# A change to a kernel

A Trainium2 kernel in raw Bass. Each change is traced through the code before it is run; then its result is given, and at the end why.

## The inputs

From the reference program:

~~~python
D_MODEL = 1024
BATCH = 1
SEQ = 1024
DEPTH = 1
GRID_W = 64
CTX_LEN = 256
N_MIXERS = 4
D_MIX = D_MODEL
D_GROUP = D_MIX // N_MIXERS
CHUNK = 64
SHORT_CONV = 3
N_DIR = 2
EPS = 1e-6
N_MOD = 6
GLA_HEADS = 4
GLA_DK = D_GROUP // (2 * GLA_HEADS)
GLA_DV = D_GROUP // GLA_HEADS
GLA_RANK = 16
GLA_TAU = 16.0
HY_ORDER = 2
HY_EMB = 33
HY_BANDS = (HY_EMB - 1) // 2
HY_FILTER_HIDDEN = 64
HY_DECAY_TARGET = 1e-2
HY_FAST_DECAY = 0.3
HY_SLOW_DECAY = 1.5
MB_HEADS = 4
MB_HEADDIM = D_GROUP // MB_HEADS
MB_STATE = 128
MB_GROUPS = 2
MB_CONV_CH = D_GROUP + 2 * MB_GROUPS * MB_STATE
DN_HEADS = 4
DN_DK = D_GROUP // DN_HEADS
DN_DV = D_GROUP // DN_HEADS
N_EXPERTS = 16
EC_CAPACITY = 2
D_EXPERT = 1024
GLA_COLS = 2 * GLA_HEADS * GLA_DK + 2 * D_GROUP + N_DIR * GLA_RANK
HY_COLS = (HY_ORDER + 1) * D_GROUP
MB_COLS = D_GROUP + MB_CONV_CH + N_DIR * MB_HEADS
DN_COLS = 4 * D_GROUP + 2 * N_DIR * DN_HEADS
D_IN_PROJ = GLA_COLS + HY_COLS + MB_COLS + DN_COLS
F32 = jnp.float32
~~~

The reference program's inputs, by name, type and shape:

~~~text
x: float32 [1, 1024, 1024]
c: float32 [1, 1024]
ctx: float32 [1, 256, 1024]
c_ctx: float32 [1024]
w_mod: float32 [1, 1024, 6144]
b_mod: float32 [1, 6144]
norm_g: float32 [1, 4, 1024]
w_in: float32 [1, 1024, 3640]
w_out: float32 [1, 1024, 1024]
gla_w2: float32 [1, 2, 16, 128]
gla_b: float32 [1, 2, 128]
gla_norm: float32 [1, 256]
hy_conv_w: float32 [1, 3, 768]
hy_conv_b: float32 [1, 768]
hy_w1: float32 [1, 33, 64]
hy_b1: float32 [1, 64]
hy_w2: float32 [1, 64, 64]
hy_b2: float32 [1, 64]
hy_w3: float32 [1, 64, 64]
hy_b3: float32 [1, 64]
hy_w4: float32 [1, 64, 1024]
hy_freq: float32 [1, 3, 64]
hy_d: float32 [1, 2, 256]
mb_conv_w: float32 [1, 3, 768]
mb_conv_b: float32 [1, 768]
mb_a_log: float32 [1, 2, 4]
mb_dt_bias: float32 [1, 2, 4]
mb_d: float32 [1, 4]
mb_norm: float32 [1, 256]
dn_conv_w: float32 [1, 3, 768]
dn_a_log: float32 [1, 2, 4]
dn_dt_bias: float32 [1, 2, 4]
dn_norm: float32 [1, 256]
moe_router: float32 [1, 1024, 16]
moe_w_gate: float32 [1, 16, 1024, 1024]
moe_w_up: float32 [1, 16, 1024, 1024]
moe_w_down: float32 [1, 16, 1024, 1024]
~~~

## The kernel

This version passes the check below. Parts that the changes do not touch are left out, as marked.

~~~python
import math
from collections import namedtuple
from contextlib import contextmanager
import numpy as np
import concourse.bass as bass
from concourse import mybir
F32 = mybir.dt.float32
F32R = mybir.dt.float32r
U32 = mybir.dt.uint32
ACT = mybir.ActivationFunctionType
ALU = mybir.AluOpType
AX = mybir.AxisListType
P = 128
D = 1024
KD = D // P
SEQ, CTX = 1024, 256
TOK = SEQ + CTX
CT, LT = CTX // P, SEQ // P
# ... lines 19 to 23 left out
DG = 256
# ... lines 25 to 30 left out
HY0, MB0, DN0 = 800, 1568, 2600
WCOLS = 1024
NE = 16
# ... lines 34 to 37 left out
CHUNKS = ((0, 256), (256, 512), (768, 512))
PADS = (0, 257, 258, 1283)
CTX_AT, LAT_AT = 1, 259
SBUF0, SBUF_END = 16512, 229344
# ... lines 42 to 45 left out
    low = (j <= c).astype(f)
# ... lines 47 to 64 left out
        offs, at = {}, 0
# ... lines 66 to 72 left out
BT = BASE // P
# ... lines 74 to 81 left out
    taps = np.stack([np.stack([f(th * (m + at)) for at in (0, 2)]) for f in (np.cos, np.sin)]).astype(np.float32)
# ... lines 83 to 95 left out
    (tab, _), (gla_tab, _) = tables()
    half, half_t, taps, turn = dft_tables()
# ... lines 98 to 100 left out
    def __init__(self, nc, at, end=SBUF_END):
        self.nc, self.at, self.end = nc, at, end
# ... lines 103 to 139 left out
def Stage(nc, name, sems):
    if len(SPENT) > SPENT_MAX:
        nc.clear_and_free_semaphores(list(SPENT))
        nc.all_engine_barrier()
        SPENT.clear()
    if not STAGES:
        STAGES.append(nc.alloc_semaphore("stage_ended"))
    STAGES.append(name)
    named = {}
    for n in sems.split():
        n, _, ring = n.partition("*")
        got = [nc.alloc_semaphore(f"{name}_{n}{i}") for i in range(int(ring or 1))]
        SPENT.extend(got)
        named[n] = got if ring else got[0]
    block = Programs(nc, STAGES[0], 5 * (len(STAGES) - 1))
    yield namedtuple("Signals", ["block", *named])(block, *named.values())
    block.end()
class Store:
    pass
def keep_busy(nc, S, bank, count):
    for _ in range(count):
        nc.tensor.matmul(S.ps[:, bank, 0:256], S.t("ident"), S.tab[:, 0:256], start=True, stop=True)
XB, PIECE_K = 10, 2
X_WITH = ((0, 1), (2, 3), (4, 5), (6, 7), (8, 9), (), (), ())
def modulate(nc, S, A):
    with Stage(nc, "mod", f"cond silu_c tabs params rows_in padded x_in*{XB} w_in*8 ss rt xs_done tr evac_a evac_v prod "
# ... lines 166 to 170 left out
        low = Plan(nc, S.yT_at, S.hT_at)
# ... lines 172 to 270 left out
        def _(dve):
# ... lines 272 to 279 left out
            def evac(t):
                dve.wait_ge(s.tr, t + 1)
                bank = 6 * (t % 2) + 1
# ... lines 283 to 352 left out
                    nc.tensor.transpose(S.ps[:, 7, 0:72], prow[:, :], S.t("ident")[0:72, 0:72]).then_inc(s.pcols_t, 1)
# ... lines 354 to 362 left out
    src = A["w_in"][0, :, col:col + n].rearrange("(p k) n -> p k n", p=P)
# ... lines 364 to 372 left out
    def pe(self, s, pe, i):
        pass
    def act(self, s, act, i):
        pass
    def dve(self, s, dve, ch, i):
        pass
# ... lines 379 to 388 left out
def load_weights(sp, S, A, col, n):
    src = A["w_in"][0, :, col:col + n].rearrange("(p k) n -> p k n", p=P)
    for h in range(2):
# ... lines 392 to 398 stand in the diff
    lat = [not ctx or bool(b.get("latents")) for b in blocks]
# ... lines 400 to 405 stand in the diff
        cv = [plan.take(f"{name}_conv{b}", [P, 1284]) for b in range(2)]
        held = plan if act_at is None else Plan(nc, act_at)
        out = [held.take(f"{name}_act{b}", [P, TOK]) for b in range(2)]
        NB = len(blocks)
        toks = [i for i, b in enumerate(blocks) if b["tok"] is not None]
        groups = {i: ((2, 6), (6, 10)) if lat[i] else ((0, 2), (2, 6), (6, 10)) for i in toks}
        turned = {i: sum(len(groups[j]) for j in toks if j < i) + sum(n for j, n in side.extra.items() if j <= i)
                  for i in toks}
        side.first = {j: turned[j - 1] + len(groups[j - 1]) for j in side.extra}
        side.base = base
# ... lines 416 to 427 left out
        def to_tokens(pe, i):
# ... lines 429 to 433 left out
            for g, (t0, t1) in enumerate(groups[i]):
# ... lines 435 to 438 left out
                for t in range(t0, t1):
# ... lines 440 to 446 left out
                        src = dst(i)[:, t * P - tok0:(t + 1) * P - tok0]
                    last = nc.tensor.transpose(S.ps[:, 6 + n % 2, (t - t0) * P:(t - t0 + 1) * P], src,
# ... lines 449 to 468 stand in the diff
                                        ALU.subtract).then_inc(s.w_lo, 1)
        def rounded(pe, i, c, out):
            out = out.rearrange("p (a b) -> p a b", a=2)
            t0 = chunks[c][0]
# ... lines 473 to 487 stand in the diff
            if i >= 2:
                act.wait_ge(s.prod, base[i - 1])
            col = blocks[i]["col"]
            for ks in (slice(0, 4), slice(4, KD)) if i == 0 else (slice(0, KD),):
                nc.scalar.activation(ring[:, i % 2, ks, :], w[:, ks, col:col + P], ACT.Copy).then_inc(s.w_hi, 1)
        def part_low(dve, i):
            dve.wait_ge(s.w_hi, i + 2)
            if not lat[i]:
                dve.wait_ge(s.prod, base[i] + 1)
            col = blocks[i]["col"]
            nc.vector.tensor_tensor(w_low[:, :, col:col + P], w[:, :, col:col + P], ring[:, i % 2, :, :].bitcast(F32),
                                    ALU.subtract).then_inc(s.w_lo, 1)
        def partly(pe, i, cs):
            col = blocks[i]["col"]
            pairs = lambda c: S.ps[:, 3 * (i % 2) + c, :].rearrange("p (a b) -> p a b", a=2)
            high = lambda k, c: part[k][:, 2 * (chunks[c][0] - CTX) // 512:2 * (chunks[c][0] - CTX) // 512 + 2, :]
            for c in cs:
                t0 = chunks[c][0]
                for k in range(KD):
                    if k == 0 or i == 0 and k == 4:
                        pe.wait_ge(s.w_hi, i + 2 if i or k else 1)
# ... lines 509 to 511 left out
            pe.wait_ge(s.w_lo, i + 1)
            for c in cs:
                for k in range(KD):
                    last = nc.tensor.matmul(pairs(c), w_low[:, k, col:col + P], high(k, c), start=False, stop=(k == KD - 1))
                last.then_inc(s.prod, 1)
        @s.block.tensor
        def _(pe):
            if not weights:
                pe.wait_ge(S.w_ready, S.w_count)
            if not ctx or lat[0]:
                keep_busy(nc, S, 7, 3)
            def bank_free(i, c):
# ... lines 524 to 542 stand in the diff
                        for c in group:
                            bank_free(i, c)
                        partly(pe, i, group)
                if i == ahead - 1:
                    norm.pe(s, pe)
                if i >= 1 and blocks[i - 1]["tok"] is not None:
                    to_tokens(pe, i - 1)
                side.pe(s, pe, i)
            if blocks[NB - 1]["tok"] is not None:
                to_tokens(pe, NB - 1)
            if later:
                pe.wait_ge(s.evac, base[NB - 1])
                pe.wait_ge(s.tok_e, turned[toks[-1]] + len(groups[toks[-1]]))
                side.end_pe(s, pe)
# ... lines 557 to 563 stand in the diff
            norm.act(s, act)
            side.start_act(s, act)
            act.wait_ge(s.zeroed, 1)
            def finish(i):
# ... lines 568 to 572 left out
                c = cv[i % 2]
                f = ACT.Silu if b["silu"] else ACT.Identity
                if not lat[i]:
# ... lines 576 to 582 stand in the diff
                if part and ahead <= i + 1 < NB:
                    part_high(act, i + 1)
                if i >= 2:
                    act.wait_ge(s.conv_done, i - 1)
                for x, c in enumerate(mine[i]):
                    t0, n = chunks[c]
                    if i >= 1 and c == (1 if part and not lat[i] else NC - 1):
                        if not blocks[i - 1].get("plain"):
# ... lines 591 to 597 stand in the diff
                        l0 = t0 - CTX
                        r0 = l0 // GRID_W
                        if b["colmajor"]:
# ... lines 601 to 624 left out
        def _(dve):
            ch = Chain(dve, s.conv_ch)
            def copy_tokens(i):
                b = blocks[i]
                for g, (t0, t1) in enumerate(groups[i]):
                    n = turned[i] + g
                    dve.wait_ge(s.tok_t, n + 1)
                    src = S.ps[:, 6 + n % 2, 0:(t1 - t0) * P].rearrange("p (t c) -> p t c", c=P)
                    a0 = b.get("first", CT if lat[i] else 0)
# ... lines 634 to 641 stand in the diff
                norm.dve(s, dve, ch)
            else:
# ... lines 644 to 650 stand in the diff
                if i >= 1 and blocks[i - 1]["tok"] is not None:
                    copy_tokens(i - 1)
                side.copies(s, dve, i)
                if i == NB - 1:
                    side.mid_dve(s, dve)
# ... lines 656 to 671 left out
class HeadNorm:
    sems = " sil nsq red rt ntr cp"
    def __init__(self, nc, S, o, gate, weight, gate_first, out, sq, stat, colmajor, banks, extra=None,
                 ready=False):
        self.ready = ready
        self.nc, self.S, self.o, self.gate, self.gate_first, self.out = nc, S, o, gate, gate_first, out
# ... lines 678 to 686 left out
    def act_out(self, s, act):
        S = self.S
        for g in range(4):
            act.wait_ge(s.ntr, g + 1)
            kb, half = g // 2, g % 2
# ... lines 692 to 699 left out
    def dve(self, s, dve, ch, between=None):
        nc, o, sq, st, gate = self.nc, self.o, self.sq, self.st, self.gate
        n = LT * HEADS
        o4 = o[:, :, :].rearrange("p t (h v) -> p (t h) v", v=HV)
        if self.extra is not None:
            self.extra(dve, ch)
        if self.gate_first:
            dve.wait_ge(s.sil, 1)
            ch(nc.vector.tensor_tensor(o[:, :, :], o[:, :, :], gate[:, :, :], ALU.mult))
        ch(nc.vector.tensor_tensor(sq[:, :, :], o[:, :, :], o[:, :, :], ALU.mult))
        if between is not None:
            between()
        nc.vector.tensor_reduce(st[:, 0, :], sq[:, :, :].rearrange("p t (h v) -> p (t h) v", v=HV), AX.X, ALU.add
                                ).then_inc(s.red, 1)
        dve.wait_ge(s.rt, 1)
        ch(nc.vector.reciprocal(st[:, 2, :], st[:, 1, :]))
        scaled = nc.vector.tensor_tensor(o4, o4, st[:, 2, :].unsqueeze(2).to_broadcast([P, n, HV]), ALU.mult)
        if self.gate_first:
            scaled.then_inc(s.nsq, 1)
        else:
            ch(scaled)
            if not self.ready:
                dve.wait_ge(s.sil, 1)
            nc.vector.tensor_tensor(o[:, :, :], o[:, :, :], gate[:, :, :], ALU.mult).then_inc(s.nsq, 1)
    def pe(self, s, pe):
        S = self.S
        pe.wait_ge(s.nsq, 1)
        for g in range(4):
            kb, half = g // 2, g % 2
            for t in range(4):
                last = self.nc.tensor.transpose(S.ps[:, self.banks[g], t * P:(t + 1) * P],
                                                self.o[:, half * 4 + t, kb * P:(kb + 1) * P], S.t("ident"))
            last.then_inc(s.ntr, 1)
    def free(self, s, pe, bank):
        if bank in self.held:
            pe.wait_ge(s.cp, self.held.pop(bank))
# ... lines 736 to 739 left out
def gla(nc, S, A):
    plan = Plan(nc, S.stage_at)
    v = plan.take("gla_v", [P, T, DG])
    og = plan.take("gla_og", [P, LT, DG])
# ... lines 744 to 757 left out
    high = lambda k, x: h_high[k].rearrange("p a b -> p (a b)")[:, x.start - CTX:x.stop - CTX]
# ... lines 759 to 768 left out
        low = Plan(nc, S.yT_at, S.hT_at)
# ... lines 770 to 1057 left out
            ch(nc.vector.tensor_scalar(mrow[:, 0, :], mrow[:, 0, :], S.t("ident")[0:4, 1:2], None, ALU.add))
            nc.vector.tensor_tensor(mrow[:, 0, :], mrow[:, 0, :], mrow[:, 1, :], ALU.mult).then_inc(s.rows_done, 1)
    plan.at = mark
    with Stage(nc, "gla_s", "cum exps prep_v prep_p attn masked o kv s_use s_ch o_out cleared split moved chain") as s:
# ... lines 1062 to 1071 left out
        low = Plan(nc, S.yT_at, S.yT_at + 2 * SEQ * 4)
        am = [low.take(f"gla_attn{b}", [P, HEADS, P]) for b in range(2)]
        Sd = [low.take(f"gla_state{b}", [P, DG]) for b in range(4)]
        U = units()
        N = len(U)
# ... lines 1077 to 1218 left out
    first = st < T - st + 1
# ... lines 1220 to 1234 left out
        self.A = A
        self.rows = plan.take("mb_rows", [T * 8, P])
        self.nc, self.S, self.dt, self.ga, self.cu, self.eu = nc, S, dt, ga, cu, eu
# ... lines 1238 to 1242 left out
    def pe(self, s, pe, i):
        if i == 4:
            pe.wait_ge(s.sp, 1)
            gate_sums(self.nc, self.S, s, pe, self.ga, 0).then_inc(s.sums, 1)
        if i == 6:
            pe.wait_ge(s.cums, 1)
            self.nc.tensor.transpose(self.S.ps[0:T * 8, 3, 0:P], self.cu[:, 0, :, :].rearrange("p d n -> p (d n)"),
                                     self.S.t("ident")).then_inc(s.rows_t, 1)
# ... lines 1251 to 1277 left out
    def dve(self, s, dve, ch, i):
        nc, rate = self.nc, self.rate
        if i == 0:
            dtf = self.by_token(self.dt)
            nc.vector.tensor_tensor(dtf, dtf, self.S.gates[:, 1, :].unsqueeze(1).to_broadcast([P, T, 8]), ALU.add
                                    ).then_inc(s.biased, 1)
        if i == 1:
            dve.wait_ge(s.e2, 1)
            ch(nc.vector.scalar_tensor_tensor(self.flat(self.dt), self.flat(self.dt), 0.0, self.abs[:, :], ALU.max, ALU.add))
            dve.wait_ge(s.ea, 1)
            ch(nc.vector.tensor_scalar(rate[:, :], rate[:, :], -1.0, None, ALU.mult))
            nc.vector.tensor_tensor(self.by_token(self.ga), self.by_token(self.dt),
                                    rate[:, :].unsqueeze(1).to_broadcast([P, T, 8]), ALU.mult).then_inc(s.sp, 1)
        if i == 5:
            dve.wait_ge(s.ea, 2)
            nc.vector.tensor_copy(self.cu[:, :, :, :], self.sums()).then_inc(s.cums, 1)
MASKED = 1e30
def mamba(nc, S, A, norm):
# ... lines 1296 to 1317 left out
        blocks.append(dict(col=256 + b * P, tap=24 + b, step=6, bias=42 + b, silu=True, colmajor=True, cm=cm, tok=tok,
                           latents=b >= 4))
    for b in range(2):
        blocks.append(dict(col=b * P, plain=True, colmajor=True, cm=None, tok=z[:, :, b * P:(b + 1) * P], latents=True))
    project_conv(nc, S, A, "mb_c", blocks, Plan(nc, small, small + 4 * 5152), norm, gates, part=S.mb_high, ring=ring,
                 w=S.w, w_low=S.w_low, act_at=S.stage_at + 3 * T * DG * 4)
    plan.at = mark
    with Stage(nc, "mb_s", "r_in*4 ready seg masked cb at xdt xde y y_out st s_new chain") as s:
# ... lines 1326 to 1332 left out
        U = units()
        N = len(U)
# ... lines 1335 to 1479 left out
    S.mb_y = nc.alloc_sbuf_tensor_at("mb_y", [P, 2, SEQ], F32, offset=S.stage_at + T * DG * 4)
# ... lines 1481 to 1484 left out
DN_RING = 4
OG_AHEAD = 2
def row_cols(x, t, d):
    return x[:, t, d, :].unsqueeze(2).to_broadcast([P, HEADS, HV])
def deltanet(nc, S, A, norm):
# ... lines 1490 to 1494 left out
    og = plan.take("dn_og", [P, LT, DG])
# ... lines 1496 to 1509 left out
        blocks.append(dict(col=b * P, tap=48 + b, step=6, bias=None, silu=True, colmajor=False, cm=None, tok=tok,
                           latents=b < 2))
    project_conv(nc, S, A, "dn_c", blocks, Plan(nc, SBUF_END - CONV_BYTES), norm,
                 DeltaGates(nc, S, A, qt, kt, qT, kT, ga, be, bec, cu, eu, dec, og, Plan(nc, mark, SBUF_END - CONV_BYTES)),
                 part=S.dn_high, ring=nc.alloc_sbuf_tensor_at("dn_w_hi", [P, 2, KD, P], F32R, offset=work_at),
                 w=S.dn_w, w_low=S.dn_w_low)
    low = Plan(nc, S.w_at, S.stage_at)
# ... lines 1517 to 1527 left out
    ma_st = [nc.alloc_semaphore(f"dn_ma_st{i}") for i in range(DN_RING)]
    g_in = nc.alloc_semaphore("dn_gather")
    hy_w = [nc.alloc_semaphore(f"hy_w_in{j}") for j in range(4)]
    flat = lambda x: x[:, :, :].rearrange("p h c -> p (h c)")
    U = units()
    N = len(U)
    HEAD = DN_GROUP + 3
    def lat(n):
# ... lines 1536 to 1547 left out
    def stored(b, n):
        return sum(80 if m < 2 * DN_GROUP else 16 for m in range(b, n, DN_RING))
    def store_blocks(sp, n, tile, sem):
        _, st, d, _ = U[n]
        at = st // 4 * P * 1024 + blocks_at(st, d) * 1024
# ... lines 1553 to 1564 left out
        at = st // 4 * P * 1024 + blocks_at(st, d) * 1024
# ... lines 1566 to 1583 left out
    def substitute(ops, ch, first=0, end=DB - 1):
        for j in range(first, end):
# ... lines 1586 to 1588 left out
                                 bd[:, j:j + 1, 0:c].to_broadcast([P, i, c]), ALU.mult))
            last = ops.tensor_tensor(bd[:, j + 1:DB, 0:c], bd[:, j + 1:DB, 0:c], t, ALU.subtract)
            if j < end - 1:
# ... lines 1592 to 1602 stand in the diff
            eng.dma_start(flat(R[n % 5]), rows.partition_broadcast(P)).then_inc(s.r_in[n % 5], 16)
        @s.block.sync
        def _(sp):
            def store(n):
                b = n % DN_RING
                sp.wait_ge(s.mt, n + 1)
                if n < NX:
                    sp.dma_start(A["dn_ma"][n, :, 0:512], MA[b][:, 0, :, :].rearrange("p h c -> p (h c)")
                                 ).then_inc(ma_st[b], 16)
                    return
                sp.wait_ge(s.at, lat(n))
                sp.dma_start(A["dn_ma"][n], MA[b][:, :, :, :].rearrange("p a h c -> p (a h c)")).then_inc(ma_st[b], 16)
            def blocks(n):
                sp.wait_ge(s.mt, n + 1)
# ... lines 1617 to 1626 left out
                blocks(n)
                store(n)
            for n in range(HEAD, N):
# ... lines 1630 to 1635 stand in the diff
            for st in range(2):
                load_mt(sp, st)
            sp.wait_ge(s.moved, 32)
            sp.wait_ge(s.taken, 1)
            collect(sp, 1)
            sp.wait_ge(s.sub, 2)
            put_blocks(sp, 0, s.d_st)
            sp.wait_ge(s.d_st, 16)
            load_blocks(sp, 0, 0)
        @s.block.tensor
        def _(pe):
            def turn(n):
                if n < HEAD + 2:
                    pe.wait_ge(s.kb, n + 1)
# ... lines 1650 to 1657 left out
                    last = nc.tensor.transpose(S.ps[:, 6, p * P:(p + 1) * P], Kb[n % 2][:, p * P:(p + 1) * P], S.t("ident"))
# ... lines 1659 to 1665 left out
            for n in range(N):
# ... lines 1667 to 1678 left out
                last.then_inc(s.kk, 1)
# ... lines 1680 to 1683 left out
                if n >= NX:
# ... lines 1685 to 1688 left out
                    for h in range(HEADS):
                        r = slice((h % 2) * HV, (h % 2 + 1) * HV)
                        last = nc.tensor.matmul(S.ps[:, 4 + h % 2, h // 2 * P:(h // 2 + 1) * P], kT[r, h // 2, ts_],
# ... lines 1692 to 1698 stand in the diff
                _, st, d, t = U[n]
                act.wait_ge(s.r_in[n % 5], 16 * (n // 5 + 1))
# ... lines 1701 to 1704 left out
                last.then_inc(s.e0, 1)
                act.wait_ge(s.e0, n + 1)
                nc.scalar.activation(flat(R[n % 5]), flat(R[n % 5]), ACT.Exp, scale=-1.0).then_inc(s.e, 1)
                if n >= HEAD:
                    act.wait_ge(s.kbt, n + 1)
                    nc.scalar.activation(KbT[n % 2][:, :, :].rearrange("p a c -> p (a c)"), S.ps[:, 6, 0:DG], ACT.Copy
                                         ).then_inc(s.kbc_a, 1)
                for g in range(OG_AHEAD, LT):
                    if n == (0 if g == OG_AHEAD else HEAD + g - OG_AHEAD):
                        act.wait_ge(s.og, g - OG_AHEAD + 1)
                        nc.scalar.activation(og[:, g, :], S.ps[:, 7, 0:DG], ACT.Copy).then_inc(s.og_out, 1)
                if 2 <= n < N - 3:
                    act.wait_ge(s.mt, n - 1)
                    if n - 2 >= HEAD:
                        act.wait_ge(s.em_v, n - 2 - HEAD + 1)
# ... lines 1720 to 1725 stand in the diff
        @s.block.gpsimd
        def _(pool):
            pc = Chain(pool, s.pchain)
            def scaled(n):
                _, st, d, t = U[n]
                if n >= 2:
                    pool.wait_ge(s.kbt, n - 1)
                heads = lambda x: x.rearrange("p (h v) -> p h v", v=HV)
                nc.gpsimd.tensor_tensor(heads(Kb[n % 2][:, :]), heads(kt[:, t, :]), row_cols(be, t, d), ALU.mult
                                        ).then_inc(s.kb, 1)
            scaled(0)
            scaled(1)
            clear(nc.gpsimd, pc).then_inc(s.cleared, 1)
# ... lines 1739 to 1754 left out
        def _(dve):
# ... lines 1756 to 1766 left out
            def products(n):
# ... lines 1768 to 1773 left out
                if n >= NX:
# ... lines 1775 to 1777 left out
                    else:
# ... lines 1779 to 1781 left out
                        dve.wait_ge(s.em_v, n - HEAD + 1)
                    dve.wait_ge(s.qk, m + 1)
# ... lines 1784 to 1790 left out
            for n in range(HEAD, N):
                if n + 2 < N:
                    scaled(n + 2)
                products(n)
                if n == HEAD + LT - OG_AHEAD:
                    dve.wait_ge(s.og_out, LT - OG_AHEAD)
# ... lines 1797 to 1802 stand in the diff
    with Stage(nc, "dn_s", "p5 p_sb pd tb dt rhs y yc z zc dz x tr wt ws vn qo ke kv s_new av o_out zero taken sub d_st chain "
                           "pchain moved gated") as s:
# ... lines 1805 to 1863 left out
        def _(pe):
            def p5(st, d):
# ... lines 1866 to 1873 left out
                D = (B1, B2)[d][i]
# ... lines 1875 to 1878 left out
            def pd(st, d):
# ... lines 1880 to 1884 left out
                D = (B2, B1)[d][i]
# ... lines 1886 to 2134 left out
    S.norm_end, S.hy_w = og_end, hy_w
# ... lines 2136 to 2141 left out
        high, low = S.dn_high[k][:, t // 2, half], S.h_low[:, k, c0:c0 + P]
        nc.tensor.matmul(out, high, S.dn_wg_high[:, k, :], start=(k == 0), stop=False)
        nc.tensor.matmul(out, low, S.dn_wg_high[:, k, :], start=False, stop=False)
        last = nc.tensor.matmul(out, high, S.dn_wg_low[:, k, :], start=False, stop=(k == KD - 1))
    return last
class DeltaGates(Side):
# ... lines 2148 to 2150 left out
        self.nc, self.S, self.A, self.qt, self.kt, self.qT, self.kT = nc, S, A, qt, kt, qT, kT
        self.ga, self.be, self.bec, self.cu, self.eu, self.dec, self.og = ga, be, bec, cu, eu, dec, og
# ... lines 2153 to 2156 left out
        self.rows = small.take("dn_rows", [T * 8, P])
# ... lines 2158 to 2202 left out
    def dve(self, s, dve, ch, i):
        nc, eu, be, ss = self.nc, self.eu, self.be, self.ss
        if i == 1:
            dve.wait_ge(s.sums, 1)
            nc.vector.tensor_copy(self.cu[:, :, :, :], self.S.ps[:, 3, 0:240].rearrange("p (w d n) -> p w d n", w=3, d=2)
                                  ).then_inc(s.cums, 1)
            dve.wait_ge(s.g_hi, 1)
            nc.vector.tensor_tensor(self.S.dn_wg_low[:, :, :], self.S.dn_wg[:, :, :], self.S.dn_wg_high[:, :, :].bitcast(F32),
                                    ALU.subtract).then_inc(s.g_lo, 1)
        if i == 2:
            dve.wait_ge(s.kept, 32)
            ch(nc.vector.tensor_tensor(self.sq[:, :, :], self.qt[:, :, :], self.qt[:, :, :], ALU.mult))
            nc.vector.tensor_reduce(ss[:, 0, 0:LT, :].rearrange("p t h -> p (t h)"), self.heads(self.sq), AX.X, ALU.add
                                    ).then_inc(s.redq, 1)
            dve.wait_ge(s.exps, 1)
            dve.wait_ge(s.sg, 1)
            for d in range(2):
                ch(nc.vector.tensor_tensor(self.bec[:, :, d, :], eu[:, 0, d, :].rearrange("p (t h) -> p t h", h=HEADS),
                                           be[:, :, d, :], ALU.mult))
                total = eu[:, 2, d, :].rearrange("p (t a b) -> p t a b", a=2, b=2)
                ch(nc.vector.tensor_copy(self.dec[0:HV, d, :, :], total[0:HV, :, :, 0]))
                ch(nc.vector.tensor_copy(self.dec[HV:P, d, :, :], total[HV:P, :, :, 1]))
        if i == 3:
            dve.wait_ge(s.root, 1)
            self.unit_rows(ch, self.qt, 0, LT, s.qn)
            ch(self.k_squares(s, dve, ch, 0))
        if i == 4:
            self.k_squares(s, dve, ch, 1).then_inc(s.redk, 1)
            dve.wait_ge(s.root, 2)
            self.unit_rows(ch, self.kt, LT, T, s.kn)
# ... lines 2233 to 2246 left out
    def pe(self, s, pe, i):
        nc, S, ident = self.nc, self.S, self.S.t("ident")
        if i == 1:
            pe.wait_ge(s.sp, 1)
            pe.wait_ge(s.cp, 4)
            gate_sums(nc, S, s, pe, self.ga, 3).then_inc(s.sums, 1)
        if i == 2:
            pe.wait_ge(s.cums, 1)
        if i == 4:
            pe.wait_ge(s.qn, 1)
            for g in range(4):
                n = self.first[4] + g
                pe.wait_ge(s.tok_e, n - 1)
                for t in range(4):
                    last = nc.tensor.transpose(S.ps[:, 6 + n % 2, t * P:(t + 1) * P],
                                               self.qt[:, g % 2 * 4 + t, g // 2 * P:(g // 2 + 1) * P], ident)
                last.then_inc(s.tok_t, 1)
        if i == 5:
            pe.wait_ge(s.kn, 1)
            for g in range(6):
                pe.wait_ge(s.evac, self.base[5 if g < 3 else 6])
                p, t0 = g % 2, g // 2 * 4
                for t in range(t0, min(t0 + 4, T)):
                    last = nc.tensor.transpose(S.ps[:, g, (t - t0) * P:(t - t0 + 1) * P], self.kt[:, t, p * P:(p + 1) * P],
                                               ident)
                if g == 5:
                    last = nc.tensor.transpose(S.ps[0:T * 8, g, 2 * P:3 * P],
                                               self.cu[:, 0, :, :].rearrange("p d n -> p (d n)"), ident)
                last.then_inc(s.ktr, 1)
            for t in range(OG_AHEAD):
                pe.wait_ge(s.kcp, t + 1)
                if t == 0:
                    pe.wait_ge(s.g_lo, 1)
                gate_product(nc, S, S.ps[:, t, 0:DG], t).then_inc(s.og, 1)
# ... lines 2281 to 2288 left out
    def last_act(self, s, act):
        nc = self.nc
        for g in range(6):
            p, t0 = g % 2, g // 2 * 4
# ... lines 2293 to 2300 left out
class FilterLayers(Side):
    HF, EMB = 64, 33
    sems = "small lin arg sin side_ch folded ready"
    def __init__(self, nc, A, plan):
        HF, EMB = self.HF, self.EMB
        self.nc, self.A, self.at = nc, A, plan.at
        self.h = plan.take("hy_h", [2 * HF, SEQ])
        self.w4 = plan.take("hy_fw3", [2 * HF, 2 * DG])
# ... lines 2309 to 2315 left out
        self.both = self.nc.alloc_sbuf_tensor_at("hy_fw3_both", [2 * HF, 2, DG], F32, offset=self.feats_at)
        self.end = plan.at
    def load(self, s, sp):
        A, bs, fr, ws = self.A, self.bs, self.fr, self.ws
        sp.dma_start(self.feats[:, :], A["feats"]).then_inc(s.small, 16)
        for r in range(2):
            rows = slice(r * self.HF, (r + 1) * self.HF)
# ... lines 2323 to 2329 left out
    def pe(self, s, pe, i):
        if i % 2 or i > 4:
            return
        if i == 0:
            pe.wait_ge(s.small, 21 * 16)
        else:
            pe.wait_ge(s.sin, i // 2)
        rhs = self.feats if i == 0 else self.h
        for c in range(2):
            last = self.nc.tensor.matmul(self.ps[:, 2 + 3 * c, :], self.ws[i // 2][:, :, :].rearrange("k r c -> k (r c)"),
                                         rhs[0:self.EMB if i == 0 else self.HF, c * 512:(c + 1) * 512],
                                         start=True, stop=True)
        last.then_inc(s.lin, 1)
    def rows(self, q):
        return slice(q * self.HF, (q + 1) * self.HF)
    def taps(self, n):
        bank = 6 - 2 * (n % 2)
        for q in range(2):
            r, lt = self.rows(q), self.order[n]
            last = self.nc.tensor.matmul(self.ps[:, bank + q, :], self.h[r, lt * P:(lt + 1) * P],
                                         self.both[r, :, :].rearrange("p d c -> p (d c)"), start=True, stop=True)
        return last
    def end_pe(self, s, pe):
        pe.wait_ge(s.sin, 3)
        pe.wait_ge(s.folded, 2)
        for q in range(2):
            self.nc.tensor.matmul(self.ps[0:1, q, 0:DG], self.h[self.rows(q), 0:1], self.w4[self.rows(q), 0:DG],
                                  start=True, stop=True)
        self.taps(0).then_inc(s.ready, 1)
        pe.wait_ge(s.ready, 1)
    def act(self, s, act, i):
        if i % 2 or i > 4:
# ... lines 2362 to 2364 left out
    def dve(self, s, dve, ch, i):
        if i % 2 or i > 4:
            return
        i //= 2
        nc, arg, rnd = self.nc, self.arg, self.rnd
        TWO_PI = 2.0 * math.pi
        MAGIC = 12582912.0
        dve.wait_ge(s.lin, i + 1)
        if i == 0:
            w4 = self.w4
            for d, op in enumerate((ALU.add, ALU.subtract)):
                nc.vector.tensor_tensor(self.both[:, d, :], w4[:, 0:DG], w4[:, DG:2 * DG], op).then_inc(s.folded, 1)
        for c in range(2):
            ch(nc.vector.tensor_scalar(arg[:, c * 512:(c + 1) * 512], self.ps[:, 2 + 3 * c, :],
                                       self.bs[:, i:i + 1], self.fr[:, i:i + 1], ALU.add, ALU.mult))
        ch(nc.vector.tensor_scalar(rnd[:, :], arg[:, :], 1.0 / TWO_PI, MAGIC, ALU.mult, ALU.add))
        ch(nc.vector.tensor_scalar(rnd[:, :], rnd[:, :], -MAGIC, None, ALU.add))
        hi = 6.28125
        ch(nc.vector.scalar_tensor_tensor(arg[:, :], rnd[:, :], -hi, arg[:, :], ALU.mult, ALU.add))
        ch(nc.vector.scalar_tensor_tensor(arg[:, :], rnd[:, :], -(TWO_PI - hi), arg[:, :], ALU.mult, ALU.add))
        nc.vector.tensor_scalar(arg[:, :], arg[:, :], 3.1415925, -3.1415925, ALU.min, ALU.max).then_inc(s.arg, 1)
def hyena(nc, S, A, norm):
# ... lines 2387 to 2394 left out
        blocks.append(dict(col=b * P, tap=b, step=6, bias=18 + b, silu=False, colmajor=False, cm=cm, tok=tok,
                           by_class=True))
    side = FilterLayers(nc, A, Plan(nc, S.norm_end))
    side.ps = S.ps
    win = Plan(nc, mark).take("hy_window", [P, LT, DG])
    win_in = nc.alloc_semaphore("hy_win_in")
    side.win, side.win_in = win, win_in
# ... lines 2402 to 2408 stand in the diff
    taps = low.take("hy_taps", [P, LT, 2, 2, DG])
    fwd = low.take("hy_fwd", [P, 2, LT, BASE])
# ... lines 2411 to 2414 left out
    high = plan.at
# ... lines 2416 to 2427 left out
    S.w_out = Plan(nc, S.hT_at + KD * D * 4, S.stage_at).take("w_out", [P, KD, D])
# ... lines 2429 to 2431 left out
    with Stage(nc, "hy_f", "tables turn_in d_in centre conv_1 conv_2 x2 taps tapped first skipped mixed even odd copied turned added_even "
# ... lines 2433 to 2457 left out
        def _(pe):
# ... lines 2459 to 2494 left out
            last.then_inc(s.first, 1)
            pe.wait_ge(s.first, 1)
        @s.block.vector
        def _(dve):
            dve.wait_ge(win_in, 16)
            for n, lt in enumerate(ORDER_T):
                bank = 6 - 2 * (n % 2)
                if n:
                    dve.wait_ge(s.taps, n)
                nc.vector.tensor_tensor(taps[:, lt, :, :, :].rearrange("p d q c -> p q d c"),
                                        S.ps[:, bank:bank + 2, :].rearrange("p q (d c) -> p q d c", d=2),
                                        win[:, lt, :].unsqueeze(1).unsqueeze(1).to_broadcast([P, 2, 2, DG]), ALU.mult
                                        ).then_inc(s.tapped, 1)
                if n == 0:
                    dve.wait_ge(s.tapped, 1)
                    dve.wait_ge(s.d_in, 16)
                    nc.vector.tensor_tensor(taps[0:1, 0, 1, :, :], S.ps[0:1, 0:2, 0:DG],
                                            win[0:1, 0, :].unsqueeze(1).to_broadcast([1, 2, DG]), ALU.mult
                                            ).then_inc(s.skipped, 1)
                    dve.wait_ge(s.skipped, 1)
                    nc.vector.scalar_tensor_tensor(taps[0:1, 0, 0, :, :].rearrange("p q c -> p (q c)"), dv[:, :], 1.0 / SEQ,
                                                   taps[0:1, 0, 1, :, :].rearrange("p q c -> p (q c)"), ALU.mult, ALU.add
# ... lines 2517 to 2579 left out
    low = Plan(nc, S.hT_at, S.stage_at)
    inv = low.take("hy_inv", [P, 2, BT, SEQ])
    assert low.at <= S.hT_at + KD * D * 4
    S.part = [nc.alloc_sbuf_tensor_at(f"y_part{j}", [P, D], F32, offset=at)
              for j, at in enumerate((SBUF_END - 8288, SBUF_END - 4192, S.spare_at, S.spare_at + 4096))]
    plan = Plan(nc, high)
    with Stage(nc, "hy_d", "tab fwd even odd_half ab x p yc pq w inv z fin part put") as s:
# ... lines 2587 to 2605 left out
        def _(pe):
# ... lines 2607 to 2615 left out
            def inverse(u):
# ... lines 2617 to 2624 left out
                for r in range(CLASSES):
                    bank, at = 4 + r // 2, (r % 2) * 256
                    first, end = b == 0 and r % 2 == 0, b == BT - 1 and r % 2 == 1
# ... lines 2628 to 2760 left out
    low = Plan(nc, S.hT_at, S.hT_at + KD * D * 4)
    rows = low.take("row_broadcasts", [P, 3, D])
# ... lines 2763 to 2767 left out
    low = Plan(nc, S.hT_at + 2 * KD * D * 4)
# ... lines 2769 to 2865 left out
            nc.tensor.matmul(S.ps[h:h + HALF_AT, 7, 0:P], sm[t % 4][:, :], S.t("ident"), start=True, stop=True).then_inc(s.at, 1)
# ... lines 2867 to 2883 left out
            nc.tensor.transpose(S.ps[:, 7, 0:2 * KD], rr[:, :], S.t("ident")[0:2 * KD, 0:2 * KD]).then_inc(s.rr_t, 1)
# ... lines 2885 to 2934 left out
            def high(t):
                k = cut(t)
                if t >= 4:
                    act.wait_ge(s.y, t - 3)
                nc.scalar.activation(yh[t][:, k, :], tile_cols(S.yT, t)[:, k, :], ACT.Copy).then_inc(s.yh, 1)
# ... lines 2940 to 3061 left out
PIECES, RAW, RING, EARLY = 12, 6, 4, 4
# ... lines 3063 to 3071 left out
    src = A[("moe_w_gate", "moe_w_up", "moe_w_down")[w]][0, e, :, :].rearrange("(p k) n -> p k n", p=P)
# ... lines 3073 to 3075 left out
    N = NE * PIECES
# ... lines 3077 to 3088 left out
    high = Plan(nc, S.raw_at + EARLY * 8192, S.x1_at)
# ... lines 3090 to 3098 left out
    last = Plan(nc, S.moe_at)
    S.m = [last.take(f"moe_rows{t}", [P, D]) for t in range(LT)]
    S.g = last.take("gate_row", [P, D])
    S.m_in = [nc.alloc_semaphore(f"fin_m_in{t}") for t in range(LT)]
    S.g_in = nc.alloc_semaphore("fin_g_in")
    S.fin_at = last.at
# ... lines 3105 to 3146 left out
                last = nc.tensor.transpose(S.ps[:, k // 4, (k % 4) * P:(k % 4 + 1) * P], xs[:, k::KD], S.t("ident"))
# ... lines 3148 to 3152 left out
                last = nc.tensor.transpose(S.ps[:, k // 4, (k % 4) * P:(k % 4 + 1) * P], a[:, k::KD], S.t("ident"))
            last.then_inc(s.atr, 1)
        def product(pe, q, h, l, bank, halves=(0, 1), done=s.used):
# ... lines 3156 to 3169 left out
                last = nc.tensor.transpose(S.ps[:, b, 0:NE], x[half, :], S.t("ident")[half, half])
# ... lines 3171 to 3379 left out
    S = Store()
    SPENT.clear()
    STAGES.clear()
    (tab, S.off), (gla_tab, S.goff) = tables()
    S.gn = gla_tab.shape[1]
    plan = Plan(nc, SBUF0)
    S.tab = plan.take("tables", [P, tab.shape[1]])
# ... lines 3387 to 3439 left out
    def t(name):
        o, n = S.off[name]
        return S.tab[:, o:o + n]
# ... lines 3443 to 3499 left out
~~~

## The check

Each version is built for the chip and then run in the instruction-level simulator with its race detector on. The run must end, and the outputs must be finite and agree with the reference within bounds. A version can fail by a data race, a semaphore race, a deadlock, NaN or inf, wrong values, a read of memory that it has not written, or a refusal by the build. The simulator fills memory that was never written with NaN and refuses most reads of bytes that still belong to an earlier tile.

## Change 1, to the kernel above

~~~diff
--- before.py
+++ after.py
@@ -392,7 +392,7 @@
         sp.dma_start(S.w[:, 4 * h:4 * h + 4, 0:n], src[:, 4 * h:4 * h + 4, :]).then_inc(S.w_ready, 16)
     S.w_count += 32
 def project_conv(nc, S, A, name, blocks, plan, norm, side, ctx=True, weights=None, later=False, part=None, ring=None, w=None, w_low=None,
-                 act_at=None):
+                 act_at=None, first=None):
     chunks = CHUNKS if ctx else CHUNKS[1:]
     NC = len(chunks)
     tok0 = 0 if ctx else CTX
@@ -400,6 +400,7 @@
     mine = [[c for c in range(NC) if not (lat[i] and chunks[c][0] < CTX)] for i in range(len(blocks))]
     base = [sum(len(m) for m in mine[:i]) for i in range(len(blocks) + 1)]
     lo = [LAT_AT if x else CTX_AT for x in lat]
+    start = 0 if first is None else 1
     with Stage(nc, name, "zeroed prod evac centre conv_ch conv_done tok_t tok_e cm_done w_hi w_lo "
                          + side.sems + norm.sems) as s:
         line = [plan.take(f"{name}_line{b}", [P, 1284]) for b in range(2)]
@@ -449,20 +450,22 @@
                                                S.t("ident"))
                 last.then_inc(s.tok_t, 1)
         QUARTERS = (0, 1, 2, 3)
+        def bank(i, c):
+            return 3 * ((i + start) % 2) + c
         def w_high(i, k):
             return S.w_low[:, k, HY_COLS + P * (i % 2):HY_COLS + P * (i % 2) + P]
         def split_high(act, i):
-            for j in QUARTERS if i == 0 else (None,):
-                if i == 0:
+            for j in QUARTERS if i == start else (None,):
+                if i == start:
                     act.wait_ge(weights[j], 16)
                 ks = slice(0, KD) if j is None else slice(2 * j, 2 * j + 2)
                 col = blocks[i]["col"]
                 nc.scalar.activation(w_high(i, ks), S.w[:, ks, col:col + P], ACT.Copy).then_inc(s.w_hi, 1)
         def split_low(dve, i, quarters=range(4)):
-            for x, j in enumerate(QUARTERS if i == 0 else (None,)):
+            for x, j in enumerate(QUARTERS if i == start else (None,)):
                 if x not in quarters:
                     continue
-                dve.wait_ge(s.w_hi, x + 1 if i == 0 else i + 4)
+                dve.wait_ge(s.w_hi, x + 1 if i == start else i - start + 4)
                 ks = slice(0, KD) if j is None else slice(2 * j, 2 * j + 2)
                 col = blocks[i]["col"]
                 nc.vector.tensor_tensor(S.w_low[:, ks, col:col + P], S.w[:, ks, col:col + P], w_high(i, ks).bitcast(F32),
@@ -473,15 +476,15 @@
             a0 = (t0 - CTX) // CTX
             col = blocks[i]["col"]
             for x, k in enumerate([2 * j + e for j in QUARTERS for e in range(2)]):
-                if c == mine[i][0] and (i == 0 and k % 2 == 0 or x == 0):
-                    pe.wait_ge(s.w_lo, x // 2 + 1 if i == 0 else i + 4)
+                if c == mine[i][0] and (i == start and k % 2 == 0 or x == 0):
+                    pe.wait_ge(s.w_lo, x // 2 + 1 if i == start else i - start + 4)
                 high = S.h_high[k][:, a0:a0 + 2, :]
                 low = S.h_low[:, k, t0:t0 + 512].rearrange("p (a b) -> p a b", a=2)
                 nc.tensor.matmul(out, w_high(i, k), high, start=(x == 0), stop=False)
                 nc.tensor.matmul(out, w_high(i, k), low, start=False, stop=False)
                 last = nc.tensor.matmul(out, S.w_low[:, k, col:col + P], high, start=False, stop=(x == KD - 1))
             return last
-        ahead = 2 if part and lat[0] and lat[1] else 1
+        ahead = 2 if first is not None or part and lat[0] and lat[1] else 1
         def part_high(act, i):
             if i == 0:
                 act.wait_ge(S.w_ready, S.w_count)
@@ -524,19 +527,26 @@
                 if i >= 2 and base[i - 2] + sum(x <= c for x in mine[i - 2]):
                     pe.wait_ge(s.evac, base[i - 2] + sum(x <= c for x in mine[i - 2]))
                 if i >= 1:
-                    norm.free(s, pe, 3 * (i % 2) + c)
+                    norm.free(s, pe, bank(i, c))
             for i, b in enumerate(blocks):
+                if i < start:
+                    for c in mine[i]:
+                        nc.tensor.matmul(S.ps[:, 7, 0:256], S.t("ident"), S.tab[:, 0:256], start=True, stop=True
+                                         ).then_inc(s.prod, 1)
+                    continue
                 for c in mine[i]:
                     t0, n = chunks[c]
                     if part and t0 >= CTX:
                         continue
                     bank_free(i, c)
                     if weights:
-                        last = rounded(pe, i, c, S.ps[:, 3 * (i % 2) + c, :])
+                        last = rounded(pe, i, c, S.ps[:, bank(i, c), :])
                     for k in range(0 if weights else KD):
-                        last = nc.tensor.matmul(S.ps[:, 3 * (i % 2) + c, 0:n], (S.w if w is None else w)[:, k, b["col"]:b["col"] + P],
+                        last = nc.tensor.matmul(S.ps[:, bank(i, c), 0:n], (S.w if w is None else w)[:, k, b["col"]:b["col"] + P],
                                                 S.hT[:, k, t0:t0 + n], start=(k == 0), stop=(k == KD - 1))
                     last.then_inc(s.prod, 1)
+                    if i == start == 1 and c == mine[i][0]:
+                        side.pe(s, pe, 0)
                 if part:
                     cs = [c for c in mine[i] if chunks[c][0] >= CTX]
                     for group in [[c] for c in cs] if lat[i] else [cs]:
@@ -557,7 +567,7 @@
         @s.block.scalar
         def _(act):
             if weights:
-                split_high(act, 0)
+                split_high(act, start)
             if part:
                 for i in range(ahead):
                     part_high(act, i)
@@ -576,7 +586,7 @@
                     nc.scalar.activation(d[:, 0:CTX], c[:, CTX_AT:CTX_AT + CTX], f)
                 nc.scalar.activation(d[:, CTX - tok0:TOK - tok0], c[:, LAT_AT:LAT_AT + SEQ], f).then_inc(s.cm_done, 1)
             for i, b in enumerate(blocks):
-                if weights and i + 1 < NB:
+                if weights and start < i + 1 < NB:
                     if i >= 1:
                         act.wait_ge(s.prod, base[i])
                     split_high(act, i + 1)
@@ -591,7 +601,7 @@
                             finish(i - 1)
                         side.act(s, act, i - 1)
                     act.wait_ge(s.prod, base[i] + x + 1)
-                    src = S.ps[:, 3 * (i % 2) + c, 0:n]
+                    src = S.ps[:, bank(i, c), 0:n] if i >= start else first[:, t0 - CTX:t0 - CTX + n]
                     if t0 < CTX:
                         d = line[i % 2][:, CTX_AT:CTX_AT + CTX]
                     else:
@@ -634,8 +644,8 @@
                     nc.vector.tensor_copy(b["tok"][:, t0 - a0:t1 - a0, :], src[:, :, b.get("sub", 0):P]
                                           ).then_inc(s.tok_e, 1)
             if weights:
-                split_low(dve, 0, range(3))
-                norm.dve(s, dve, ch, lambda: split_low(dve, 0, range(3, 4)))
+                split_low(dve, start, range(3))
+                norm.dve(s, dve, ch, lambda: split_low(dve, start, range(3, 4)))
             elif part and lat[0]:
                 for i in range(ahead):
                     part_low(dve, i)
@@ -644,7 +654,7 @@
                 norm.dve(s, dve, ch, (lambda: part_low(dve, 0)) if part else None)
             side.start_dve(s, dve, ch)
             for i, b in enumerate(blocks):
-                if weights and i + 1 < NB:
+                if weights and start < i + 1 < NB:
                     split_low(dve, i + 1)
                 if part and ahead <= i + 1 < NB and lat[i + 1]:
                     part_low(dve, i + 1)
@@ -1592,11 +1602,15 @@
                 ch(last)
         return last
     plan = Plan(nc, mark)
-    with Stage(nc, "dn_a", "r_in*5 e0 e kb kb_v kbt kbc kbc_a em em_v kk qk mt at og og_out zeroed cleared taken sub d_st moved chain pchain") as s:
+    with Stage(nc, "dn_a", "r_in*5 e0 e kb kb_v kbt kbc kbc_a em em_v kk qk mt at og og_out zeroed cleared taken sub d_st moved chain pchain "
+                            "hy_in hy_hi hy_lo hy_prod hy_out") as s:
         R = [plan.take(f"dn_rel{i}", [P, HEADS, P]) for i in range(5)]
         Kb = [plan.take(f"dn_k_beta{i}", [P, DG]) for i in range(2)]
         KbT = [plan.take(f"dn_k_betaT{i}", [P, 2, P]) for i in range(2)]
         MA = [plan.take(f"dn_ma{i}", [P, 2, HEADS, P]) for i in range(DN_RING)]
+        at_block = lambda k, name, dt: nc.alloc_sbuf_tensor_at(name, [P, KD, P], dt, offset=S.yT_at + k * SEQ * 4)
+        hw, hw_low, hw_high = at_block(4, "hy_w_first", F32), at_block(4, "hy_w_first_lo", F32R), at_block(5, "hy_w_first_hi", F32R)
+        S.hy_first = nc.alloc_sbuf_tensor_at("hy_first_line", [P, SEQ], F32, offset=SBUF_END - 384 - SEQ * 4)
         def load(eng, n):
             _, st, d, t = U[n]
             rows = A["dn_cum"][(d * T + t) * HEADS:(d * T + t + 1) * HEADS, :].rearrange("h c -> (h c)")
@@ -1630,6 +1644,9 @@
                 if n < 2 * DN_GROUP:
                     blocks(n)
                 store(n)
+                if n == N - 4:
+                    sp.wait_ge(s.og, LT - OG_AHEAD)
+                    sp.dma_start(hw[:, :, :], A["w_in"][0, :, HY0:HY0 + P].rearrange("(p k) n -> p k n", p=P)).then_inc(s.hy_in, 16)
             for k in (1, 4):
                 sp.dma_start(S.h_high[k].bitcast(F32), S.dn_high[k].bitcast(F32)).then_inc(s.moved, 16)
             sp.wait_ge(s.zeroed, 1)
@@ -1692,7 +1709,22 @@
                                                 qT[r, h // 2, tl], start=True, stop=True)
                     last.then_inc(s.qk, 1)
             pe.wait_ge(s.kbc_a, N - HEAD)
-            keep_busy(nc, S, 6, 24)
+            pe.wait_ge(s.og_out, LT - OG_AHEAD)
+            pe.wait_ge(s.hy_hi, 1)
+            high = lambda k, c: S.dn_high[k][:, 2 * c:2 * c + 2, :]
+            low = lambda k, c: S.h_low[:, k, CTX + c * 512:CTX + c * 512 + 512].rearrange("p (a b) -> p a b", a=2)
+            pair = lambda c: S.ps[:, 6 + c, :].rearrange("p (a b) -> p a b", a=2)
+            for c in range(2):
+                for k in range(KD):
+                    nc.tensor.matmul(pair(c), hw_high[:, k, :], high(k, c), start=(k == 0), stop=False)
+                    nc.tensor.matmul(pair(c), hw_high[:, k, :], low(k, c), start=False, stop=False)
+            pe.wait_ge(s.hy_lo, 1)
+            for c in range(2):
+                for k in range(KD):
+                    last = nc.tensor.matmul(pair(c), hw_low[:, k, :], high(k, c), start=False, stop=(k == KD - 1))
+            last.then_inc(s.hy_prod, 1)
+            pe.wait_ge(s.mt, N - 1)
+            keep_busy(nc, S, 0, 16)
         @s.block.scalar
         def _(act):
             for n in range(N):
@@ -1720,6 +1752,11 @@
                     elif n - 2 >= NX:
                         act.wait_ge(s.em, lat(n - 2))
                     load(nc.scalar, n + 3)
+            act.wait_ge(s.hy_in, 16)
+            nc.scalar.activation(hw_high[:, :, :], hw[:, :, :], ACT.Copy).then_inc(s.hy_hi, 1)
+            act.wait_ge(s.hy_prod, 1)
+            act.wait_ge(ma_st[(N - 1) % DN_RING], stored((N - 1) % DN_RING, N))
+            nc.scalar.activation(S.hy_first[:, :], S.ps[:, 6:8, :].rearrange("p a b -> p (a b)"), ACT.Copy).then_inc(s.hy_out, 1)
             act.wait_ge(s.zeroed, 1)
             act.wait_ge(s.d_st, 16)
             load_blocks(nc.scalar, 0, 1)
@@ -1797,6 +1834,8 @@
                     for x in B1:
                         last = nc.vector.memset(x[:, :, :], 0.0)
                     last.then_inc(s.zeroed, 1)
+            dve.wait_ge(s.hy_hi, 1)
+            nc.vector.tensor_tensor(hw_low[:, :, :], hw[:, :, :], hw_high[:, :, :].bitcast(F32), ALU.subtract).then_inc(s.hy_lo, 1)
             dve.wait_ge(s.sub, 1)
             substitute(nc.vector, Chain(dve, s.chain), HANDED).then_inc(s.sub, 1)
     plan = Plan(nc, mark)
@@ -2402,7 +2441,7 @@
     ORDER_T = (0, 1, 4, 5, 2, 6, 3, 7)
     side.order = ORDER_T
     line, conv = project_conv(nc, S, A, "hy_c", blocks, Plan(nc, SBUF_END - 384 - CONV_BYTES), norm, side, ctx=False,
-                              weights=S.hy_w, later=True)
+                              weights=S.hy_w, later=True, first=S.hy_first)
     assert side.end <= SBUF_END - 384 - CONV_BYTES
     h, w4 = side.h, side.w4
     low = Plan(nc, S.hT_at, S.stage_at)
~~~

### Trace

1. The diff, in order.
- `project_conv` gains `first`, and `start` is 1 when it is given.
- `bank(i, c)` is `3*((i+start)%2)+c`. The split waits are rebased on `start`, and `ahead` becomes 2 with `first`.
- PE skips block 0, giving dummy matmuls into bank 7 that increment `prod`. `side.pe(0)` moves into block 1.
- ACT and DVE splits start at `start`. The block 0 evacuation reads `first`.
- `dn_a` gains five semaphores, `hw`/`hw_low` on yT slot 4, `hw_high` on slot 5, and `S.hy_first` of 4096 bytes near the top of SBUF.
- SP loads `hw` at n = N-4. PE adds products into banks 6 and 7 and moves `keep_busy` to bank 0. ACT adds a rounding and an evacuation, and DVE adds a subtraction.
- `hyena` passes `S.hy_first`.

2. Prod counts in `hy_c`. With `ctx=False`, `mine[i]` is [0, 1] and `base` is 0, 2, 4 and so on. PE gives prod 1 and 2 from the dummies. Block 1 gives 3 and 4. ACT waits 1 and 2 for block 0, then 3 and 4. Only PE increments `prod`, and the Trainium skill's tensor-engine page states that matmuls complete in program order. The numbering holds.

3. Split counts. `split_high(1)` gives `w_hi` 1 to 4, waiting on each `weights[j]`. `split_low(1)` waits 1 to 4 and gives `w_lo` 1 to 4. PE in block 1 waits x//2+1. ACT at i=0 tests `1 < 1`, which is false. At i=1 it waits prod 2 and calls `split_high(2)` into slot 0, giving `w_hi` 5. DVE waits 2-1+4 = 5, and PE block 2 waits `w_lo` 5. At i=2 ACT waits prod 4 and overwrites slot 1, which block 1 used and has finished with. The last block, 5, has both waits at 8: counts are 4 + 4. Correct.

4. Banks. Block 1 takes 0 and 1, block 2 takes 3 and 4, block 3 takes 0 and 1. `bank_free(3, c)` waits for evac 3 or 4, which is block 1's evacuation. Block 2 finds 3 and 4 guarded by `norm.free`. Block 1 calls `norm.free` on 0 or 1 before `norm.pe`; would that deadlock? The old order wrote norm banks after block 0 had filled 0 and 1, with no evacuation wait between, so the norm cannot hold 0 or 1. No wait is taken there.

5. `side.pe(0)` writes banks 2 and 5 before `norm.pe` instead of after. Formerly it followed `norm.pe` with no free, so the norm holds neither 2 nor 5. Every block's iteration still calls its side once: block 0's `continue` drops `side.pe(0)`, and block 1's first chunk supplies it. DVE's `dve.wait_ge(s.lin, 1)` is met after one chunk of block 1, which needs only `w_lo` 1 to 4, given before the DVE loop. There is no cycle.

6. Does `to_tokens(pe, 0)` collide with norm transposes now placed right before it? It uses banks 6 and 7. The free calls inside it, if any, are in left-out lines. `dn_c` already uses `ahead` 2 with `norm.pe` at i=1 directly before `to_tokens(0)`, which suggests a guard, but its norm banks are not printed. This remains unproved.

7. Block 0's source. `first[:, t0-CTX:t0-CTX+n]` gives 0:512 and 512:1024 of 1024 columns. `hy_first` starts at SBUF_END-384-4096 = 224864. The conv plan ends at or below 228960, so its last tile, `act1`, may cover it. Its writer is ACT's `finish(1)`, which runs while evacuating block 2, long after ACT's own reads in block 0. Padding memsets touch `line` or `cv`, which are lower. ACT's `act.wait_ge(s.conv_done, i - 1)` in block 2 stands between them, so that overlap is ordered.

8. `dn_a` load. SP waits `og` 6 before writing `hw`. The last gate product belongs to a unit no later than DVE's `og_out` wait at HEAD+6, and SP at n=N-4 has already waited `mt` N-3. PE does not wait on this SP load inside its unit loop, so no cycle appears. The wait frees anything that the gate products read in slots 4 and 5.

9. Rounding. ACT waits `hy_in` 16, and only one DMA increments it. It writes `hw_high` and increments `hy_hi`. DVE waits `hy_hi` and writes `hw_low` over `hw`, in place at equal offsets, after ACT has finished reading. PE waits `hy_lo` before reading `hw_low`. All matmul operands are F32R, and `hw_high` and `hw_low` are written by an engine as F32R.

10. Products. Bank 6 is last read by ACT copying `KbT`, closed by `kbc_a` N-HEAD. Bank 7 is closed by `og_out` 6. Each bank gets one `start=True` and then additions, banks 6 and 7 being separate zero regions. The stop comes at k=7 of the low pass. Chunk c uses `dn_high[k][:, 2c:2c+2, :]` and low tokens from 256+512c, so the columns match `rounded`, and the three terms are the same. ACT waits `hy_prod`, incremented by the last matmul, which covers the earlier ones by completion order.

11. `keep_busy` into bank 0 waits `mt` N-1, so all units through N-2 have been consumed. Unit N-1 is odd for N = 20, and the qk code puts paired heads on banks 4 and 5. The kk banks are left out; an alternating layout would leave bank 0 to even units.

12. `hy_first` against the MA ring. ACT waits for the complete count of `ma_st[(N-1)%4]`, thus for all stores from MA[3], the topmost tile. Whether another MA tile or a `dn_s` tile reaches 224864 depends on `mark`, which is left out.

13. Slots 4 and 5 against SP's copies into `h_high[1]` and `h_high[4]`. Those copies are issued after the unit loop with no wait on `hy_prod`. If either destination were slot 4 or 5, the product's reads would race. The h_high placement is left out, so this is open. The source, `dn_high`, is only read by both sides.

14. Forecast. Every printed count, bank and operand closes. The riskiest new access is `hw`/`hw_high` on yT slots 4 and 5, closed against its former gate users by `sp.wait_ge(s.og, LT - OG_AHEAD)`. `hy_first` is closed by the `ma_st` wait as far as shown. Unprinted placements leave a race as the main alternative, yet no printed line establishes one. A pass is forecast.

Verdict before the run: it passes the check (chance of passing: 66 in 100).

### Result

The version failed with a data race.

~~~text
PsumBankConflict: PSUM bank conflict (core 0): Activation READ(ps) and the earlier PE WRITE(ps) both use PSUM bank 1, partitions 0-31, and nothing orders them: the earlier instruction is PE instruction #3213 and engine Activation is only synchronized with PE instructions through #3211.
Prior Instruction I-8872 :  PE Matmult out=[dt.float32@ps_set+512:[[4096, 1], [1, 256]]] in=[dt.float32@hy_fw3_8473_set+32768:[[512, 64], [1, 256]], dt.float32@hy_h_8472_set+65536:[[1024, 64], [1, 1]]] start_tensor_calc=True stop_tensor_calc=True tile_size=(64, 32) tile_position=(64, 0) 
Current Instruction I-8962 : ACT Activation wait:S[hy_c_prod0]>=12 out=[dt.float32@hy_c_line1_8500_set+771:[[1284, 128], [1, 512]]] in=[dt.float32@ps_set+512:[[4096, 128], [1, 512]], 0, 1, 0] func=ActivationFunctionType.Copy  update:S[hy_c_evac0]++1
~~~

## Trying a fix

In `hy_c`, ACT, waiting `prod` >= 12, reads PSUM bank 1 while PE's earlier matmul writes it. That matmul is the q=1 product of `FilterLayers.end_pe`, which writes `self.ps[0:1, q, 0:DG]`, banks 0 and 1. With `base` 0, 2, ..., 12, count 12 is chunk 1 of block 5. The new `bank(i, c)` puts it in 3*((5+1)%2)+1 = 1; before, it was bank 4. Blocks using banks 0 and 1 then ended at block 4, which `pe.wait_ge(s.evac, base[NB - 1])`, count 10, covered. Bank 0 escapes because ACT calls `side.act` for block 4 after evacuating chunk 0, and PE waits `sin` 3. The wait must shift with `start` to reach 12. Moving the products would also require changing their reader in `hy_f`. Side products in banks 2 and 5 and taps in 6 and 7 avoid the shifted blocks.

~~~diff
--- before.py
+++ after.py
@@ -562,5 +562,5 @@
                 to_tokens(pe, NB - 1)
             if later:
-                pe.wait_ge(s.evac, base[NB - 1])
+                pe.wait_ge(s.evac, base[NB - 1 + start])
                 pe.wait_ge(s.tok_e, turned[toks[-1]] + len(groups[toks[-1]]))
                 side.end_pe(s, pe)
~~~

With `start` = 1 the wait is for 12, the increment attached to ACT's read of bank 1, so both `end_pe` products follow it. ACT needs only the already issued products and `side.pe(4)` to get there, so no cycle appears; calls without `first` keep their count. The first run had reached block 5, so `dn_a` and earlier blocks raised nothing. What remains is a fault hidden in the stages after `hy_c`, or wrong values in the outputs. Chance of passing: 86 in 100.

The patched version passed the check.

The run confirms that waiting for evacuation 12 removes the conflict and that no later fault shows; the patched version was not run on a chip. It cures the fault, giving up the overlap of `end_pe` with block 5's evacuation. "ACT needs only" is false: block 5 also has `act.wait_ge(s.conv_done, i - 1)`, whose increments stand in left-out lines, so that the wait closes no cycle rests on the run. Bank 0's escape through `sin` guesses at left-out lines.

## Why change 1 failed

Before the change, blocks 4 and 5 of `hy_c` held banks 0, 1 and 3, 4, so the exit wait for ten evacuations protected the fixed banks of `end_pe`. On a chip, PE can overwrite row 0, columns 0 to 255, before ACT reads them; if the accesses overlap, the Trainium skill's PSUM page gives `PSUM_COLLISION` and wrong reads. The deciding rule, from the code and that page, is that a bank belongs to its block until evacuated.

The trace in hindsight. Step 4 stopped short. It ran banks for blocks 1 to 3 ("block 3 takes 0 and 1") and stopped. It never took the last block or the exit path, though `bank` flips the parity of every block computed in `hy_c`. Carrying the list on to block 5 and putting it beside `pe.wait_ge(s.evac, base[NB - 1])` and `self.ps[0:1, q, 0:DG]` would have shown the gap.

Step 14's "Every printed count, bank and operand closes" was therefore false, and so was its "no printed line establishes one": the lines just named are all printed. Step 11 assumed an alternating kk layout rather than showing it. The concerns left open in steps 6, 12 and 13 concern code that the patched version keeps, and the simulator reported nothing there.

To carry over. When a change shifts the parity of a two-set PSUM rotation, recompute the last block's banks and compare them with every fixed bank written after the loop. Check that the exit wait, or some other ordering, covers the evacuations of the block now in those banks.
